# A change to a kernel

A Trainium2 kernel in Tile. Each change is traced through the code before it is run; then its result is given, and at the end why.

## The inputs

From the reference program:

~~~python
D_MODEL = 2048
BATCH = 1
SEQ = 256
DEPTH = 1
MIX_WIDTH = D_MODEL
DIFF_WIDTH = MIX_WIDTH // 2
MLA_WIDTH = MIX_WIDTH - DIFF_WIDTH
DH_DIFF = 64
DV_DIFF = 2 * DH_DIFF
H_DIFF = DIFF_WIDTH // DV_DIFF
QK_NOPE = 128
QK_ROPE = 64
QK_HEAD = QK_NOPE + QK_ROPE
V_MLA = 128
H_MLA = MLA_WIDTH // V_MLA
Q_LORA = 512
KV_LORA = 256
ROPE_THETA = 10000.0
D_FF = ((8 * D_MODEL + 3 * 256 - 1) // (3 * 256)) * 256
REL_BUCKETS = 32
REL_MAX_DIST = 128
Q_BLOCK = 128
EPS = 1e-6
Q_DIFF_COLS = H_DIFF * 2 * DH_DIFF
K_DIFF_COLS = H_DIFF * 2 * DH_DIFF
V_DIFF_COLS = H_DIFF * DV_DIFF
IN_COLS = Q_DIFF_COLS + K_DIFF_COLS + V_DIFF_COLS + Q_LORA + KV_LORA + QK_ROPE
MIX_WIDTH_2 = D_MODEL
GROUP_WIDTH = MIX_WIDTH_2 // 4
HEAD_DIM = 128
N_HEADS_PER_MIXER = GROUP_WIDTH // HEAD_DIM
CHUNK = 128
SHORT_CONV = 3
CONFORMER_CONV = 31
POOL_WINDOWS = (2, 4, 8, 16)
POOL_GROUP = GROUP_WIDTH // len(POOL_WINDOWS)
D_FF_2 = ((8 * D_MODEL // 3 + 255) // 256) * 256
PLE_DIM = 256
def setup_inputs(seed=0):
    out = dict(first_inputs(seed))
    for name, value in second_inputs(seed + 1).items():
        if name != "x":
            out[name + "_2"] = value
    return out
def setup_inputs(seed=0):
    import zlib
    import numpy as np
    out = dict(_drawn_inputs(seed))
    spreads = {}
    factors = {'g_norm1': 8.0,
     'g_q_diff': 8.0,
     'g_k_diff': 8.0,
     'lambda_vecs': 8.0,
     'g_subln': 24.021,
     'g_q_a': 8.0,
     'g_kv_a': 8.0,
     'g_q_mla': 8.0,
     'g_k_mla': 8.0,
     'g_norm2': 7.48,
     'sgu_ln_g_2': 49.6,
     'sgu_ln_b_2': 200.0,
     'sgu_b_2': 37.192,
     'cf_conv_b_2': 86.373,
     'cf_ln_g_2': 200.0,
     'cf_ln_b_2': 200.0,
     'norm_ple_g_2': 200.0,
     'norm_mix_g_2': 5.242,
     'pool_w_2': 3.689,
     'pool_scale_2': 8.0,
     'norm_ffn_g_2': 8.0,
     'p_2': 8.0,
     'w_ple_gate_2': 8.0,
     'w_ple_proj_2': 8.0}
    for name, (base, spread) in spreads.items():
        noise = np.random.default_rng([zlib.crc32(name.encode()), seed]).standard_normal(out[name].shape)
        drawn = base * np.exp(spread * noise) if base else spread * noise
        out[name] = __import__('jax').numpy.asarray(drawn.astype(out[name].dtype))
    for name, factor in factors.items():
        out[name] = (out[name] * factor).astype(out[name].dtype)
    return out
~~~

## The kernel

This version passes the check below. Parts that the changes do not touch are left out, as marked.

~~~python
import math
from contextlib import ExitStack
import numpy as np
import concourse.bass as bass
import concourse.tile as tile
from concourse import mybir
from concourse.masks import make_identity
F32 = mybir.dt.float32
F32R = mybir.dt.float32r
AF = mybir.ActivationFunctionType
ALU = mybir.AluOpType
AX = mybir.AxisListType
P = 128
D = 2048
NT = 2
S = 256
KD = D // P
# ... lines 18 to 21 left out
COLS = {}
def _cols_spec():
# ... lines 24 to 30 stand in the diff
        COLS[n] = (o, w)
        o += w
    return o
# ... lines 34 to 40 stand in the diff
            tc.tile_pool(name=name, bufs=bufs, **({"space": space} if space else {}))
        )
        self.const = pool("const", 1)
# ... lines 44 to 56 stand in the diff
    def nm(self, s):
        self.n += 1
        return f"{s}_{self.n}"
    def blk(self, shape=(P, 512), dt=F32, name="b"):
# ... lines 61 to 89 stand in the diff
                    self.streams.remove(st)
                    break
    def finish(self, st):
        for _ in st[0]:
            pass
        if st in self.streams:
            self.streams.remove(st)
    def col(self, name, j=0, n=1):
        o, _ = COLS[name]
        return self.cols[:, o + j:o + j + n]
# ... lines 100 to 102 left out
    def wload(self, ap, kk, w):
        nc = self.nc
        raw = self.rawp.tile([P, kk * w], F32, tag="raw", name=self.nm("raw"))
        nc.sync.dma_start(out=raw, in_=ap)
        return raw
# ... lines 108 to 114 left out
    def wtiles(self, ap, kk, w):
        raw = self.wload(ap, kk, w)
        per = 1024 // w
        for k0 in range(0, kk, per):
            n = min(per, kk - k0)
            hi, lo = self.wsplit(raw, k0 * w, n * w)
            for i in range(n):
                yield hi[:, i * w:(i + 1) * w], lo[:, i * w:(i + 1) * w]
    def mm(self, ps, x, wt, cuts, first, last):
        nc = self.nc
        (xh, xl), (wh, wl) = x, wt
        for t in range(NT):
            s = slice(t * P, (t + 1) * P)
            for j, (xx, ww) in enumerate(((xh, wh), (xh, wl), (xl, wh))):
                for c, (o, w) in enumerate(cuts):
                    nc.tensor.matmul(
                        ps[t][c][:, :w], xx[:, s], ww[:, o:o + w],
                        start=(first and j == 0), stop=(last and j == 2),
                    )
    def banks(self, n):
        a = [[None] * n for _ in range(NT)]
        for t in range(NT):
            for c in range(n):
                a[t][c] = self.acc()
        return a
# ... lines 140 to 142 left out
    def kb(pairs, k):
        h, l = pairs[k // 2]
        return h[:, k % 2, :], l[:, k % 2, :]
    def split_plain(self, src, name):
        nc = self.nc
        h, l = self.pair(name)
        v = src.rearrange("p (k s) -> p k s", k=2)
        nc.scalar.copy(h, v)
        nc.vector.tensor_tensor(out=l, in0=v, in1=h.bitcast(F32), op=ALU.subtract)
        return h, l
    def split_scaled(self, src, cols, name):
        nc = self.nc
        h, l = self.pair(name)
        v = src.rearrange("p (k s) -> p k s", k=2)
        for i in range(2):
            nc.scalar.activation(out=h[:, i, :], in_=v[:, i, :], func=AF.Copy, scale=cols[i])
            nc.vector.scalar_tensor_tensor(
                out=l[:, i, :], in0=v[:, i, :], scalar=cols[i], in1=h[:, i, :].bitcast(F32),
# ... lines 161 to 169 stand in the diff
    def rsq(self, ss, n, w, name="r"):
        nc = self.nc
# ... lines 172 to 176 left out
    def setup(self):
# ... lines 178 to 181 left out
        for t in range(NT):
            for c in range(4):
                self.x[t][c] = self.blk(name=f"x{t}{c}")
                nc.scalar.dma_start(out=self.x[t][c], in_=d["x"][t * P:(t + 1) * P, c * 512:(c + 1) * 512])
        self.ident = self.const.tile([P, P], F32, name="ident")
        make_identity(nc, self.ident)
        self.ones = self.const.tile([P, P], F32, name="ones")
        nc.vector.memset(self.ones, 1.0)
        self.mhalf = self.const.tile([P, 16], F32, name="mhalf")
        nc.vector.memset(self.mhalf, -0.5)
        self.cact = self.const.tile([P, 16], F32, name="cact")
        nc.scalar.activation(out=self.cact, in_=self.col("c", 0, 16), func=AF.Silu)
        self.A = [self.const.tile([P, 16], F32, name=f"A{i}") for i in range(2)]
        self.B = [self.const.tile([P, 16], F32, name=f"B{i}") for i in range(2)]
        self.gt = [[None] * 4 for _ in range(2)]
    def setup_late(self):
        nc, d = self.nc, self.d
        self.rows = self.const.tile([P, NROWS], F32, name="rows")
# ... lines 200 to 214 left out
        self.gqk_d = self.const.tile([P, 1], F32, name="gqk_d")
# ... lines 216 to 218 left out
        self.gsub = self.const.tile([P, 1], F32, name="gsub")
        nc.vector.tensor_scalar(out=self.gsub, in0=self.col("gsub"), scalar1=1.0 - LI, scalar2=None, op0=ALU.mult)
        self.rt = {}
        for nme, g in (("q", "gqpe"), ("k", "gkpe")):
            tt = self.const.tile([P, NT, 4, 32], F32, name=f"rt{nme}")
            gr = self.row(g).rearrange("p (a d) -> p a d", a=2)
            for t in range(NT):
                for i, (cs, half) in enumerate(((0, 0), (1, 1), (0, 1), (1, 0))):
                    nc.gpsimd.tensor_tensor(out=tt[:, t, i, :], in0=self.trig[:, t, cs, :], in1=gr[:, half, :], op=ALU.mult)
            self.rt[nme] = tt
        rb = self.blk(name="rb")
# ... lines 230 to 266 stand in the diff
            nc.vector.tensor_tensor(out=self.B[i][:, sl], in0=ps[:, 0:4], in1=bc[:, 0:4], op=ALU.add)
            nc.vector.tensor_tensor(out=sc, in0=ps[:, 4:8], in1=bc[:, 4:8], op=ALU.add)
# ... lines 269 to 271 left out
        else:
            i, j = (0, sec - 4) if sec < 6 else (1, sec - 10)
            for c in range(2):
# ... lines 275 to 282 stand in the diff
                self.gt[i][2 * j + c] = g
        yield
    def run(self, gen, n=None):
        if n is None:
            for _ in gen:
                pass
        else:
            for _ in range(n):
                next(gen, None)
    def row_stats(self, x):
        nc = self.nc
        ss = self.small(NT * 4, "ss")
# ... lines 295 to 298 left out
    def sumsq(self, a, dst):
        j = self.blk(name="junk")
        self.nc.scalar.activation(out=j, in_=a, func=AF.Square, accum_out=dst)
    def rstd(self, ss):
# ... lines 303 to 321 stand in the diff
            o = self.blk(name="xs")
# ... lines 323 to 335 stand in the diff
        for c in range(4):
            xs = self.scaled_chunk(self.x, r, c)
            for j in range(2):
                ps = self.tpair(xs, 2 * j)
# ... lines 340 to 431 stand in the diff
            self.sumsq_w(pa[t][1], 256, ss[:, 2 + t:3 + t])
        m = self.small(4, "ma")
        nc.vector.tensor_scalar(out=m[:, 0:2], in0=ss[:, 0:2], scalar1=1.0 / 512, scalar2=EPS, op0=ALU.mult, op1=ALU.add)
        nc.vector.tensor_scalar(out=m[:, 2:4], in0=ss[:, 2:4], scalar1=1.0 / 256, scalar2=EPS, op0=ALU.mult, op1=ALU.add)
        self.ra = self.small(4, "ra")
        nc.gpsimd.tensor_tensor(out=self.ra, in0=m, in1=self.mhalf[:, :4], op=ALU.pow)
# ... lines 438 to 447 stand in the diff
            raw = pa[t][1][:, 256:320]
            self.sumsq_w(raw, 64, self.sskpe[:, t:t + 1])
            o = self.smallp.tile([P, 64], F32, tag="kpe", name=self.nm("kpe"), bufs=2)
# ... lines 451 to 456 stand in the diff
    def rope(self, out, in_, which, t, nh):
# ... lines 458 to 475 left out
    def scale_groups(self, out, a, r, n):
        w = a.shape[-1] // n
        self.nc.vector.tensor_tensor(
# ... lines 479 to 488 stand in the diff
                self.head_ss(pr[t][c], 8, ss)
                r = self.rsq(ss, 64, 8)
                self.scale_groups(pr[t][c], pr[t][c], r, 8)
                yield
            for j in range(2):
                ps = self.tpair([pr[0][c], pr[1][c]], 2 * j)
                o = self.blk((P, 2, S), F32, "dT")
                v = ps.rearrange("p (k s) -> p k s", k=2)
                if scale is not None:
                    nc.scalar.activation(out=o, in_=v, func=AF.Copy, scale=scale)
# ... lines 499 to 502 left out
    def mla_proj(self):
        nc, d = self.nc, self.d
        self.kn, self.vm = [[None] * 2 for _ in range(NT)], [[None] * 2 for _ in range(NT)]
        self.qn, self.qp = [[None] * 2 for _ in range(NT)], [[None] for _ in range(NT)]
        def into(dst, col):
            def evac(t, c, ps):
# ... lines 509 to 518 stand in the diff
        kp = []
        for t in range(NT):
            ss = self.small(8, "ssk")
# ... lines 522 to 534 left out
        qp = []
# ... lines 536 to 550 left out
        self.knT, self.qnT, self.kpT, self.qpT = [], [], [], []
        for c in range(2):
            for j in range(2):
                for src, dst, sc in ((self.kn, self.knT, None), (self.qn, self.qnT, self.gqk_n)):
                    ps = self.tpair([src[0][c], src[1][c]], 2 * j)
# ... lines 556 to 598 stand in the diff
            e = softmax(*u)
            yield
            if last:
                yield from tail(*last)
            last = (u, e)
        yield from tail(*last)
    def diff_attention(self):
        nc = self.nc
        units = [(t, 2 * g + hh) for g in range(2) for t in range(NT) for hh in range(2)]
        bias = {u: self.bias(*u) for u in units[:2]}
        def softmax(g, qt, hh):
            hp = 2 * g + hh
            q = slice(qt * P, (qt + 1) * P)
            i = units.index((qt, hp))
# ... lines 613 to 619 stand in the diff
                    nc.tensor.matmul(
                        psl[c][:, j * S:(j + 1) * S], self.qdT[hp][rows, j, q], self.kdT[hp][rows, j, :],
                        start=True, stop=True,
                    )
            L = [self.blk(name="L") for _ in range(2)]
            mx = self.small(4, "mx")
# ... lines 626 to 649 left out
        self.amix, on = [], []
        def final(g, qt, po):
            ss = self.small(4, "sso")
            self.head_ss(po, 4, ss)
            r = self.rsq(ss, P, 4)
            o = self.blk(name="an")
            self.scale_groups(o, po, r, 4)
# ... lines 657 to 665 stand in the diff
        def softmax(g, qt, hh):
            hp = 2 * g + hh
            q = slice(qt * P, (qt + 1) * P)
# ... lines 669 to 687 stand in the diff
        def final(g, qt, po):
            rs = self.small(4, "rsm")
            nc.vector.reciprocal(out=rs, in_=sums.pop((g, qt)))
            o = self.blk(name="bn")
            self.scale_groups(o, po, rs, 4)
# ... lines 693 to 701 stand in the diff
        for s in range(2):
            ps = self.banks(2)
            for a, (jw, jx) in enumerate(ks):
                for i, wt in enumerate(self.wtiles(w[s, jw], 2, 1024)):
                    self.mm(ps, self.kb(pairs, 2 * jx + i), wt, self.TWO, a == 0 and i == 0, a == n - 1 and i == 1)
                    self.tick()
            for c in range(2):
                for t in range(NT):
                    evac(t, 2 * s + c, ps[t][c])
                if after:
                    after(2 * s + c)
# ... lines 713 to 718 stand in the diff
        return evac
    def add_plain(self, t, c, ps):
        self.nc.vector.tensor_tensor(out=self.x[t][c], in0=self.x[t][c], in1=ps, op=ALU.add)
    def next_h(self, gname):
        ss = self.small(NT * 4, "ssn")
        pairs = []
        def after(c):
            xs = [self.x[t][c] for t in range(NT)]
# ... lines 727 to 758 left out
    def second_mixers(self, pairs, r):
        nc, d = self.nc, self.d
        w = d["win2"]
        def slab(s):
            ps = self.banks(2)
            for j in range(8):
                for i, wt in enumerate(self.wtiles(w[s, j], 2, 1024)):
                    k = 2 * j + i
                    self.mm(ps, self.kb(pairs, k), wt, self.TWO, k == 0, k == KD - 1)
            return ps
# ... lines 769 to 771 left out
        nc.gpsimd.affine_select(out=wsg, in_=wsg, pattern=[[0, 4], [1, P]], compare_op=ALU.is_ge, fill=0.0, base=0, channel_multiplier=-1)
# ... lines 773 to 782 left out
        ps = slab(0)
        cfin = self.adap.tile([P, 4, 30 + S], F32, tag="ada", name="cfin")
        nc.gpsimd.memset(cfin[:, :, 0:30], 0.0)
        toks = []
# ... lines 787 to 803 left out
                        nc.vector.tensor_scalar(out=o, in0=src, scalar1=wcol, scalar2=self.col("cfb", b), op0=ALU.mult, op1=ALU.add)
# ... lines 805 to 816 left out
        ps = slab_conv(1)
        us, vs = [], []
# ... lines 819 to 824 left out
        for t in range(NT):
            v = vs[t]
            mv = self.small(8, "mv")
            for h in range(4):
                st = self.small(6, "bst")
# ... lines 830 to 836 left out
            for h in range(4):
                s = v[:, h * P:(h + 1) * P]
# ... lines 839 to 845 stand in the diff
                s = slice(h * P, (h + 1) * P)
                nc.vector.scalar_tensor_tensor(out=us[t][:, s], in0=sp[:, s], scalar=self.col("sgub", h), in1=us[t][:, s], op0=ALU.add, op1=ALU.mult)
        oa = [self.split_plain(self.tpair(us, 2 * j), "oa") for j in range(2)]
        ps = slab_conv(2)
        scin = self.adap.tile([P, 4, 2 + S], F32, tag="ada", name="scin")
        nc.gpsimd.memset(scin[:, :, 0:2], 0.0)
        toks = []
# ... lines 853 to 864 left out
            nc.vector.tensor_scalar(out=o, in0=scin[:, b, 0:S], scalar1=self.col("sc", 3 * b), scalar2=None, op0=ALU.mult)
            for k in (1, 2):
                nc.vector.scalar_tensor_tensor(out=o, in0=scin[:, b, k:k + S], scalar=self.col("sc", 3 * b + k), in1=o, op0=ALU.mult, op1=ALU.add)
        ps = slab_conv(3)
        self.run(cv)
        toks, zd = [], []
        for t in range(NT):
# ... lines 872 to 875 left out
            nc.scalar.activation(out=b, in_=ps[t][0], func=AF.Copy, scale=rc(t))
# ... lines 877 to 883 stand in the diff
                nc.tensor.matmul(pp[:, b * S:(b + 1) * S], zd[0][:, gs], pt[g][:, 0, :], start=True, stop=False)
# ... lines 885 to 891 stand in the diff
            od.append(self.split_scaled(pq, [self.col("psc", 2 * j + b) for b in range(2)], "od"))
        ob = []
        for j in range(2):
            tp = self.tpair(toks, 2 * j)
# ... lines 896 to 900 left out
        toks = []
# ... lines 902 to 925 left out
    def build(self, ctx):
# ... lines 927 to 943 stand in the diff
        mix = self.second_mixers(pairs, r)
        after, fin = self.next_h("gf2")
        self.dense(d["wout2"], mix, [(a, a) for a in range(8)], self.add_plain, after)
        pairs, r = fin()
        after, fin = self.next_h("gp2")
        self.ffn(pairs, r, d["wgu2"], d["wdn2"], self.add_plain, after)
        pairs, r = fin()
# ... lines 951 to 955 left out
        pp = [[None] * 4 for _ in range(NT)]
# ... lines 957 to 963 left out
        ss = self.small(NT * 4, "ss5")
# ... lines 965 to 977 left out
def _tiles(w, slabs, kk=2):
    k = w.shape[0] // (kk * P)
    out = []
    for cols in slabs:
        a = np.concatenate([w[:, o:o + n] for o, n in cols], axis=1)
        out.append(a.reshape(k, kk, P, -1).transpose(0, 2, 1, 3).reshape(k, P, -1))
    return np.ascontiguousarray(np.stack(out))
# ... lines 985 to 1007 left out
def _layout(i):
# ... lines 1009 to 1012 left out
    parts = {
# ... lines 1014 to 1018 left out
        "sc": f["sc_conv_w_2"][0].T.reshape(4, P, 3).transpose(1, 0, 2).reshape(P, 12),
# ... lines 1020 to 1025 stand in the diff
    a["rows"] = np.concatenate([
        f["g_q_mla"][0][128:], f["g_k_mla"][0][128:], f["lambda_vecs"][0].ravel(),
# ... lines 1028 to 1034 left out
    sec = []
    for base in (0, 3):
        sec += [[((base + 0) * D + 512 * q, 512), ((base + 1) * D + 512 * q, 512)] for q in range(4)]
        sec += [[((base + 2) * D + 1024 * j, 1024)] for j in range(2)]
# ... lines 1039 to 1048 stand in the diff
    a["wqp"] = _tiles(pe, [[(0, 512)]], 4)[0]
    a["wkvb"] = _tiles(f["w_kv_b"][0], [[(256 * h, 128) for h in range(8)], [(256 * h + 128, 128) for h in range(8)]])[:, 0]
    full = [[(0, 1024)], [(1024, 1024)]]
    a["wout"] = _tiles(f["w_out"][0], full)
# ... lines 1053 to 1083 left out
~~~

## The check

Each version is built for the chip and then run in the instruction-level simulator with its race detector on. The run must end, and the outputs must be finite and agree with the reference within bounds. A version can fail by a data race, a semaphore race, a deadlock, NaN or inf, wrong values, a read of memory that it has not written, or a refusal by the build. The simulator fills memory that was never written with NaN and refuses most reads of bytes that still belong to an earlier tile. Tile gives a tile its slot at its first write; tiles of one tag take their slots in the order in which the code first writes them, while other ready work may be reordered; a deadlock over slots is found when the kernel is built.

## Change 1, to the kernel above

~~~diff
--- before.py
+++ after.py
@@ -24,7 +24,7 @@
     spec = [
         ("c", 16), ("g1", 16), ("g2", 16), ("gm2", 16), ("gf2", 16), ("gp2", 16),
         ("gqa", 4), ("gkva", 2), ("gqd", 1), ("gkd", 1), ("gsub", 1), ("gqn", 1), ("gkn", 1),
-        ("sc", 12), ("cf", 124), ("cfb", 4), ("cfg", 4), ("cfbeta", 4), ("psc", 4), ("sgub", 4), ("bada", 64),
+        ("sc", 12), ("cf", 124), ("cfb", 4), ("cfg", 4), ("cfbeta", 4), ("psc", 4), ("sgub", 4), ("bada", 64), ("sel", 2),
     ]
     o = 0
     for n, w in spec:
@@ -34,7 +34,18 @@
 NCOLS = _cols_spec()
 ROWS = {"gqpe": (0, 64), "gkpe": (64, 64), "lv": (128, 256)}
 NROWS = 384
+SPLIT = [('v0','v1')]*4
+HP = None
+PE_TILES = [(1, 3, 5, 7), (), (), ()] + [(1, 3, 5, 7)] * 6 + [(), ()]
+GATE_Q = 0
+R_NXT, R_GATE, R_MLA, R_ADA, R_ATT = 0.18, [0.05, 0.05, 0.05, 0.1], 0.5, [0.25, 0.22], 2.8
 class Builder:
+    def urgent(self, gen):
+        while True:
+            with self.tc.high_priority(HP):
+                if next(gen, "end") == "end":
+                    return
+            yield
     def __init__(self, ctx, tc, d, out):
         self.tc, self.nc, self.d, self.out = tc, tc.nc, d, out
         pool = lambda name, bufs, space=None: ctx.enter_context(
@@ -44,13 +55,13 @@
         self.rawp = pool("raw", 4)
         self.hip = pool("hi", 4)
         self.lop = pool("lo", 4)
-        self.blkp = pool("blk", 61)
+        self.blkp = pool("blk", 63)
         self.smallp = pool("small", 48)
         psum = bass.MemoryType.PSUM
-        self.accp, self.lgp = pool("acc", 4, psum), pool("lg", 2, psum)
-        self.msp = [pool("ms", 1, psum), pool("po", 1, psum)]
-        self.shared = False
-        self.nbank = self.nms = 0
+        self.bankp = [pool(f"bank{i}", 1, psum) for i in range(8)]
+        self.roles = {"acc": [0, 1, 2, 4, 5], "ms": [6, 7], "ada": [3],
+                      "dlg": [4, 5], "dtp": [6], "dpo": [7], "mlg": [0], "mtp": [1], "mpo": [2]}
+        self.turn = {}
         self.streams = []
         self.dramp = pool("dr", 1, bass.MemoryType.DRAM)
         self.n = 0
@@ -61,29 +72,21 @@
         return self.blkp.tile(list(shape), dt, tag="blk", name=self.nm(name))
     def small(self, w, name="s"):
         return self.smallp.tile([P, w], F32, tag="small", name=self.nm(name))
-    def share(self, on):
-        self.shared, self.nbank, self.nms = on, 0, 0
-    def acc(self, name="a"):
-        i = self.nbank
-        self.nbank += 1
-        if self.shared or i % 6 < 4:
-            return self.accp.tile([P, 512], F32, tag="acc", name=self.nm(name))
-        return self.lg(name)
-    def lg(self, name="l"):
-        return self.lgp.tile([P, 512], F32, tag="lg", name=self.nm(name))
-    def ms(self, name="m"):
-        i = 0 if self.shared else self.nms % 2
-        self.nms += 1
-        return self.msp[i].tile([P, 512], F32, tag=("ms", "po")[i], name=self.nm(name))
-    def po(self, name="p"):
-        return self.msp[1].tile([P, 512], F32, tag="po", name=self.nm(name))
+    def bank(self, role):
+        banks = self.roles[role]
+        i = self.turn[role] = (self.turn.get(role, -1) + 1) % len(banks)
+        return self.bankp[banks[i]].tile([P, 512], F32, tag="bank", name=self.nm(role))
+    def acc(self):
+        return self.bank("acc")
+    def ms(self):
+        return self.bank("ms")
     def stream(self, gen, rate):
         st = [gen, rate, 0.0]
         self.streams.append(st)
         return st
-    def tick(self):
+    def tick(self, us=2.6):
         for st in list(self.streams):
-            st[2] += st[1]
+            st[2] += st[1] * us
             while st[2] >= 1.0:
                 st[2] -= 1.0
                 if next(st[0], "end") == "end":
@@ -161,9 +164,9 @@
                 op0=ALU.mult, op1=ALU.subtract,
             )
         return h, l
-    def transposes(self, srcs):
-        nc = self.nc
-        ps = self.ms("tp")
+    def transposes(self, srcs, role="ms"):
+        nc = self.nc
+        ps = self.bank(role)
         for i, a in enumerate(srcs):
             nc.tensor.transpose(ps[:, i * P:(i + 1) * P], a, self.ident)
         return ps
@@ -230,37 +233,60 @@
         nc.sync.dma_start(out=rb[0:32, 0:8], in_=d["rel_bias"])
         oh = self.blk(name="oh")
         nc.sync.dma_start(out=oh[0:32, :], in_=d["onehot"])
-        ps = self.ms("tb")
+        ps = self.ms()
         nc.tensor.matmul(ps[0:8, :], rb[0:32, 0:8], oh[0:32, :], start=True, stop=True)
         tb = self.blk(name="tb")
         nc.vector.tensor_copy(tb[0:8, :], ps[0:8, :])
-        self.scr = self.dramp.tile([8, P, 512], F32, name="scr")
-        nc.sync.dma_start(out=self.scr, in_=tb[0:8, :].unsqueeze(1).to_broadcast([8, P, 512]))
+        self.scr = self.dramp.tile([8, 512], F32, name="scr")
+        nc.sync.dma_start(out=self.scr, in_=tb[0:8, :])
     def bias(self, t, hp):
         b = self.blk((P, 2, S), F32, "bias")
         scr = self.scr
-        src = bass.AP(scr.tensor, scr.offset + 2 * hp * P * 512 + 255 - P * t, [[511, P], [P * 512, 2], [1, S]])
+        src = bass.AP(scr.tensor, scr.offset + 2 * hp * 512 + 255 - P * t, [[-1, P], [512, 2], [1, S]])
         self.nc.sync.dma_start(out=b, in_=src)
         return b
     def ada(self, sec):
         nc, d = self.nc, self.d
-        acc = self.adap.tile([P, 1144], F32, tag="ada", name=self.nm("ada"))[:, 0:1024]
+        on_pe = PE_TILES[sec]
+        acc = tail = None
+        if len(on_pe) < 8:
+            acc = self.adap.tile([P, 1144], F32, tag="ada", name=self.nm("ada"))[:, 0:1024]
+        if on_pe:
+            ps = self.bank("ada")
+        first = True
         for j in range(8):
             raw = self.wload(d["w_ada"][sec, j], 2, 1024)
             for i in range(2):
                 k = 2 * j + i
+                if j in on_pe:
+                    for h in range(2):
+                        o = 32 * (2 * i + h)
+                        nc.tensor.matmul(
+                            ps[o:o + 32, :], self.cact[:, k:k + 1].to_broadcast([P, 32]), raw[:, i * 1024 + h * 512:i * 1024 + h * 512 + 512],
+                            start=(j == on_pe[0]), stop=(j == on_pe[-1]), tile_position=(0, o),
+                        )
+                    continue
                 w = raw[:, i * 1024:(i + 1) * 1024]
-                if k == 0:
-                    nc.vector.tensor_scalar(out=acc, in0=w, scalar1=self.cact[:, 0:1], scalar2=None, op0=ALU.mult)
+                if first:
+                    nc.vector.tensor_scalar(out=acc, in0=w, scalar1=self.cact[:, k:k + 1], scalar2=None, op0=ALU.mult)
+                    first = False
                 else:
                     nc.vector.scalar_tensor_tensor(out=acc, in0=w, scalar=self.cact[:, k:k + 1], in1=acc, op0=ALU.mult, op1=ALU.add)
             yield
+        if on_pe:
+            tail = self.blk(name="at")
+            nc.scalar.copy(tail, ps)
+        parts = lambda o, n, rhs: [(x, y) for x, y in (
+            (acc is not None and acc[:, o:o + n], self.ones), (tail is not None and tail[:, o % 512:o % 512 + n], rhs(o // 512)),
+        ) if x is not False]
         if sec in (0, 1, 2, 3, 6, 7, 8, 9):
             i, q = (0, sec) if sec < 4 else (1, sec - 6)
             g = "g1" if i == 0 else "g2"
-            ps = self.ms("adc")
+            ps = self.ms()
             for b in range(8):
-                nc.tensor.matmul(ps[:, b:b + 1], acc[:, b * P:(b + 1) * P], self.ones[:, 0:1], start=True, stop=True)
+                pp = parts(b * P, P, lambda h: self.col("sel", h))
+                for n, (x, y) in enumerate(pp):
+                    nc.tensor.matmul(ps[:, b:b + 1], x, y[:, 0:1], start=(n == 0), stop=(n == len(pp) - 1))
             sl = slice(4 * q, 4 * q + 4)
             bc = self.col("bada", 32 * i + 8 * q, 8)
             sc = self.small(4, "sc")
@@ -275,8 +301,9 @@
                 br = self.blk(name="br")
                 o = (2 * i + j) * 1024 + c * 512
                 nc.sync.dma_start(out=br[0:1, :], in_=d["b_gate"][:, o:o + 512])
-                ps = self.ms("adr")
-                nc.tensor.matmul(ps, self.ones, acc[:, c * 512:(c + 1) * 512], start=True, stop=False)
+                ps = self.ms()
+                for n, (x, y) in enumerate(parts(c * 512, 512, lambda h: self.col("sel", h).to_broadcast([P, P]))):
+                    nc.tensor.matmul(ps, y, x, start=(n == 0), stop=False)
                 nc.tensor.matmul(ps, self.ones[0:1, :], br[0:1, :], start=False, stop=True)
                 g = self.blk(name="gt")
                 nc.scalar.copy(g, ps)
@@ -303,19 +330,23 @@
         s2 = self.small(NT, "s2")
         self.nc.vector.reduce_sum(out=s2, in_=ss.rearrange("p (t c) -> p t c", t=NT), axis=AX.X)
         return self.rsq(s2, D, NT)
-    def affine_pair(self, src, i, j, name):
-        nc = self.nc
+    def affine(self, src, i, j):
         f = self.blk((P, 2, S), F32, "hf")
         v = src.rearrange("p (k s) -> p k s", k=2)
         for b in range(2):
             k = 2 * j + b
-            nc.scalar.activation(
+            self.nc.scalar.activation(
                 out=f[:, b, :], in_=v[:, b, :], func=AF.Identity, scale=self.A[i][:, k:k + 1], bias=self.B[i][:, k:k + 1]
             )
+        return f
+    def affine_pair(self, src, i, j, name):
+        f = self.affine(src, i, j)
+        return self.split_of(f, name)
+    def split_of(self, f, name):
         h, l = self.pair(name)
-        nc.scalar.copy(h, f)
-        nc.vector.tensor_tensor(out=l, in0=f, in1=h.bitcast(F32), op=ALU.subtract)
-        return f, (h, l)
+        self.nc.scalar.copy(h, f)
+        self.nc.vector.tensor_tensor(out=l, in0=f, in1=h.bitcast(F32), op=ALU.subtract)
+        return h, l
     def scaled_chunk(self, x, r, c):
         xs = []
         for t in range(NT):
@@ -323,13 +354,10 @@
             self.nc.vector.tensor_scalar(out=o, in0=x[t][c], scalar1=r[:, t:t + 1], scalar2=None, op0=ALU.mult)
             xs.append(o)
         return xs
-    def tpair(self, toks, j):
-        return self.transposes([toks[t][:, (j + b) * P:(j + b + 1) * P] for b in range(2) for t in range(NT)])
+    def tpair(self, toks, j, role="ms"):
+        return self.transposes([toks[t][:, (j + b) * P:(j + b + 1) * P] for b in range(2) for t in range(NT)], role)
     def phase_in(self):
         nc, d = self.nc, self.d
-        ad = [self.ada(s) for s in range(12)]
-        self.ad = ad
-        self.run(ad[0])
         ss = self.row_stats(self.x)
         r = self.rstd(ss)
         xT = []
@@ -340,92 +368,86 @@
                 o = self.blk(name="xT")
                 nc.scalar.copy(o, ps)
                 xT.append(o)
-        cuts = [(0, 512), (512, 448), (960, 512)]
-        ps = self.banks(3)
-        h1 = []
-        for q in range(4):
-            f = []
-            for j in range(2):
-                ff, hl = self.affine_pair(xT[2 * q + j], 0, 2 * q + j, "h1")
-                f.append(ff)
-                h1.append(hl)
-            for i in range(4):
-                k = 4 * q + i
-                raw = self.wload(d["win_p"][k], 1, 1472)
-                for t in range(NT):
-                    for c, (o, w) in enumerate(cuts):
-                        nc.tensor.matmul(
-                            ps[t][c][:, :w], f[i // 2][:, i % 2, t * P:(t + 1) * P], raw[:, o:o + w],
-                            start=(k == 0), stop=(k == KD - 1),
-                        )
-                if q < 3:
-                    self.run(ad[q + 1], 2)
-            if q < 3:
-                self.run(ad[q + 1])
-        self.vd = [[self.blk(name="v") for _ in range(2)] for _ in range(NT)]
-        self.pa = [[self.blk(name="pa") for _ in range(2)] for _ in range(NT)]
-        for c in range(2):
-            for t in range(NT):
-                nc.scalar.copy(self.pa[t][c][:, :cuts[c][1]], ps[t][c][:, :cuts[c][1]])
-        for t in range(NT):
-            nc.vector.tensor_copy(self.vd[t][0], ps[t][2])
-            nc.vector.tensor_copy(self.vd[t][1][:, 0:P], self.pa[t][1][:, 320:448])
-        return h1
-    def phase_rest(self, h1):
-        nc, d = self.nc, self.d
-        def chain(gens):
+        ad = self.ad = [self.ada(s) for s in range(12)]
+        self.run(ad[0])
+        def chain(*gens):
             for g in gens:
                 yield from g
-        self.share(True)
-        ada = self.stream(chain(self.ad[4:10]), 0.4)
-        self.setup_late()
-        prep = self.stream(self.mla_prep(), 1)
-        q = [[self.blk(name="q") for _ in range(2)] for _ in range(NT)]
-        k = [[self.blk(name="k") for _ in range(2)] for _ in range(NT)]
-        def into(dst):
-            def evac(t, c, ps):
-                nc.scalar.copy(dst[t][c], ps)
-            return evac
-        self.slab(d["win_q"], 2, 1024, h1, range(8), into(q))
-        self.finish(prep)
-        self.mla_proj()
-        prep = self.stream(self.mla_norms(), 1.4)
-        pq = self.stream(self.diff_T(q, self.gqk_d, "qdT"), 0.5)
-        self.slab(d["win_k"], 2, 1024, h1, range(8), into(k))
-        self.finish(prep)
-        self.finish(pq)
-        pk = self.stream(self.diff_T(k, None, "kdT"), 1)
-        mla = self.stream(self.latent_attention(), 1.2)
-        self.slab(d["win_v"], 4, 384, h1, range(4), lambda t, c, ps: nc.scalar.copy(self.vd[t][1][:, P:], ps[:, :384]))
-        self.finish(pk)
-        self.finish(mla)
-        ada[1] = 0.9
-        dif = self.stream(self.diff_attention(), 1.6)
-        self.dense(d["wout"], self.bmix, [(4 + a, a) for a in range(4)], self.add_gated(0))
-        self.finish(dif)
+        names = ["a0", "a1", "q0", "q1", "k0", "k1", "v0", "v1"]
+        self.pr = {n: [self.blk(name=n) for _ in range(NT)] for n in names}
+        for q in range(4):
+            f = [self.affine(xT[2 * q + j], 0, 2 * q + j) for j in range(2)]
+            parts = [self.split_of(a, "h1") for a in f] if SPLIT[q] else None
+            if q < 3:
+                nxt = self.stream(ad[q + 1], R_NXT)
+            if q == GATE_Q:
+                self.gates = self.stream(chain(*ad[6:10], *ad[4:6]), 0)
+            if q >= GATE_Q:
+                self.gates[1] = R_GATE[q]
+            if q == 1:
+                self.setup_late()
+            for n in names:
+                w = 320 if n == "a1" else 512
+                ps = [self.acc() for _ in range(NT)]
+                if n in SPLIT[q]:
+                    for k, wt in enumerate(self.wtiles(d["win_" + n][q], 4, w)):
+                        self.mm([[p] for p in ps], self.kb(parts, k), wt, [(0, w)], k == 0, k == 3)
+                        self.tick(1.3)
+                else:
+                    raw = self.wload(d["win_" + n][q], 4, w)
+                    for k in range(4):
+                        for t in range(NT):
+                            nc.tensor.matmul(
+                                ps[t][:, :w], f[k // 2][:, k % 2, t * P:(t + 1) * P], raw[:, k * w:(k + 1) * w],
+                                start=(k == 0), stop=(k == 3),
+                            )
+                        self.tick(1.72 * w / 512)
+                for t in range(NT):
+                    o = self.pr[n][t][:, :w]
+                    if q == 0:
+                        nc.scalar.copy(o, ps[t][:, :w])
+                    else:
+                        nc.vector.tensor_tensor(out=o, in0=ps[t][:, :w], in1=o, op=ALU.add)
+                if q == 3:
+                    if n == "a1":
+                        prep = self.stream(self.urgent(self.mla_prep()), 1.0)
+                    if n == "q0":
+                        self.finish(prep)
+                        self.mla_proj()
+                        self.stream(self.urgent(self.mla_norms()), R_MLA)
+                    if n == "q1":
+                        self.stream(self.urgent(self.diff_T("q", self.gqk_d)), 0.5)
+                    if n == "k1":
+                        self.stream(self.urgent(self.diff_T("k", None)), 0.6)
+            if q < 3:
+                self.finish(nxt)
+        for st in [st for st in self.streams if st is not self.gates]:
+            self.finish(st)
+    def phase_rest(self):
+        nc, d = self.nc, self.d
+        ada = self.gates
+        ada[1] = R_ADA[0]
+        both = [self.urgent(self.latent_attention()), self.urgent(self.diff_attention())]
+        while both:
+            for g in list(both):
+                if next(g, "end") == "end":
+                    both.remove(g)
+            self.tick(R_ATT)
         ss = self.small(NT * 4, "ss2")
         def after(c):
             for t in range(NT):
                 self.sumsq(self.x[t][c], ss[:, t * 4 + c:t * 4 + c + 1])
-        self.dense(d["wout"], self.amix, [(a, a) for a in range(4)], self.add_gated(0), after)
+        ada[1] = R_ADA[1]
+        self.dense(d["wout"], self.amix + self.bmix, [(a, a) for a in range(8)], self.add_gated(0), after)
         self.finish(ada)
-        self.share(False)
+        self.roles["acc"] = [0, 1, 2, 3, 4, 5]
         return ss
-    def slab(self, w, kk, width, pairs, ks, evac):
-        cuts = [(o, min(512, width - o)) for o in range(0, width, 512)]
-        ps = self.banks(len(cuts))
-        n = len(ks) * kk
-        for a in ks:
-            for i, wt in enumerate(self.wtiles(w[a], kk, width)):
-                k = a * kk + i
-                self.mm(ps, self.kb(pairs, k), wt, cuts, k == 0, k == n - 1)
-                self.tick()
-        for c in range(len(cuts)):
-            for t in range(NT):
-                evac(t, c, ps[t][c])
+    def finish_all(self):
+        while self.streams:
+            self.finish(self.streams[0])
     def mla_prep(self):
         nc = self.nc
-        pa = self.pa
+        pa = [[self.pr["a0"][t], self.pr["a1"][t]] for t in range(NT)]
         ss = self.small(4, "ssa")
         for t in range(NT):
             self.sumsq_w(pa[t][0], 512, ss[:, t:t + 1])
@@ -438,10 +460,10 @@
         self.cqT = []
         for j in range(2):
             ps = self.tpair([pa[0][0], pa[1][0]], 2 * j)
-            self.cqT.append(self.split_scaled(ps, [self.col("gqa", 2 * j + b) for b in range(2)], "cq"))
+            self.cqT.append(self.gained(ps, "gqa", 2 * j))
             yield
         ps = self.tpair([pa[0][1], pa[1][1]], 0)
-        self.ckvT = [self.split_scaled(ps, [self.col("gkva", b) for b in range(2)], "ckv")]
+        self.ckvT = [self.gained(ps, "gkva", 0)]
         yield
         self.kpe, self.sskpe = [], self.small(2, "sskpe")
         for t in range(NT):
@@ -451,6 +473,11 @@
             self.rope(o.unsqueeze(1), raw.unsqueeze(1), "k", t, 1)
             self.kpe.append(o)
             yield
+    def gained(self, ps, g, j):
+        o = self.blk((P, 2, S), F32, "gn")
+        for b in range(2):
+            self.nc.scalar.activation(out=o[:, b, :], in_=ps[:, b * S:(b + 1) * S], func=AF.Copy, scale=self.col(g, j + b))
+        return o
     def sumsq_w(self, a, w, dst):
         j = self.blk(name="junk")
         self.nc.scalar.activation(out=j[:, :w], in_=a[:, :w], func=AF.Square, accum_out=dst)
@@ -479,10 +506,11 @@
             out=out.rearrange("p (h d) -> p h d", h=n), in0=a.rearrange("p (h d) -> p h d", h=n),
             in1=r.unsqueeze(2).to_broadcast([P, n, w]), op=ALU.mult,
         )
-    def diff_T(self, pr, scale, dst):
-        nc = self.nc
+    def diff_T(self, n, scale):
+        nc = self.nc
+        pr = [[self.pr[n + str(c)][t] for c in range(2)] for t in range(NT)]
         out = []
-        setattr(self, dst, out)
+        setattr(self, n + "dT", out)
         for c in range(2):
             for t in range(NT):
                 ss = self.small(8, "ssd")
@@ -509,10 +537,27 @@
                 dst[t][c] = self.blk(name="kv")
                 nc.scalar.activation(out=dst[t][c], in_=ps, func=AF.Copy, scale=self.ra[:, col + t:col + t + 1])
             return evac
-        self.slab(d["wkvb"][0:1], 2, 1024, self.ckvT, range(1), into(self.kn, 2))
-        self.slab(d["wqn"], 2, 1024, self.cqT, range(2), into(self.qn, 0))
-        self.slab(d["wkvb"][1:2], 2, 1024, self.ckvT, range(1), into(self.vm, 2))
-        self.slab(d["wqp"], 4, 512, self.cqT, range(1), into(self.qp, 0))
+        for w, kk, width, x, dst, col in (
+            (d["wkvb"][0:1], 2, 1024, self.ckvT, self.kn, 2), (d["wqn"], 2, 1024, self.cqT, self.qn, 0),
+            (d["wkvb"][1:2], 2, 1024, self.ckvT, self.vm, 2), (d["wqp"], 4, 512, self.cqT, self.qp, 0),
+        ):
+            n = width // 512
+            ps = self.banks(n)
+            for a in range(w.shape[0]):
+                raw = self.wload(w[a], kk, width)
+                for i in range(kk):
+                    k = a * kk + i
+                    for t in range(NT):
+                        for c in range(n):
+                            o = i * width + c * 512
+                            nc.tensor.matmul(
+                                ps[t][c], x[k // 2][:, k % 2, t * P:(t + 1) * P], raw[:, o:o + 512],
+                                start=(k == 0), stop=(k == w.shape[0] * kk - 1),
+                            )
+                    self.tick(1.72 * n)
+            for c in range(n):
+                for t in range(NT):
+                    into(dst, col)(t, c, ps[t][c])
         self.qp = [q[0] for q in self.qp]
     def mla_norms(self):
         nc = self.nc
@@ -556,43 +601,47 @@
                     o = self.blk((P, 2, S), F32, "nT")
                     v = ps.rearrange("p (k s) -> p k s", k=2)
                     if sc is None:
-                        nc.vector.tensor_copy(o, v)
+                        nc.scalar.copy(o, v)
                     else:
                         nc.scalar.activation(out=o, in_=v, func=AF.Copy, scale=sc)
                     dst.append(o)
                     yield
         for j in range(2):
-            for src, dst, sc in ((kp, self.kpT, None), (qp, self.qpT, 192 ** -0.5)):
-                ps = self.tpair(src, 2 * j)
+            o = self.blk((P, 2, S), F32, "pT")
+            nc.scalar.copy(o, self.tpair(kp, 2 * j).rearrange("p (k s) -> p k s", k=2))
+            self.kpT.append(o)
+            yield
+        for j in range(2):
+            ps = self.tpair(qp, 2 * j)
+            for b in range(2):
                 o = self.blk((P, 2, S), F32, "pT")
-                v = ps.rearrange("p (k s) -> p k s", k=2)
-                if sc is None:
-                    nc.vector.tensor_copy(o, v)
-                else:
-                    nc.scalar.activation(out=o, in_=v, func=AF.Copy, scale=sc)
-                dst.append(o)
-                yield
-    def aT(self, e):
-        ps = self.transposes([e[j][:, kt * P:(kt + 1) * P] for j in range(2) for kt in range(2)])
+                nc.gpsimd.memset(o, 0.0)
+                for h in range(2):
+                    rows = slice(64 * h, 64 * h + 64)
+                    nc.scalar.activation(out=o[rows, h, :], in_=ps[rows, b * S:(b + 1) * S], func=AF.Copy, scale=192 ** -0.5)
+                self.qpT.append(o)
+            yield
+    def aT(self, e, role):
+        ps = self.transposes([e[j][:, kt * P:(kt + 1) * P] for j in range(2) for kt in range(2)], role)
         o = self.blk((P, 2, 2, P), F32, "aT")
-        self.nc.vector.tensor_copy(o, ps.rearrange("p (j k q) -> p j k q", j=2, k=2))
+        self.nc.scalar.copy(o, ps.rearrange("p (j k q) -> p j k q", j=2, k=2))
         return o
-    def attention(self, softmax, values, final):
-        nc = self.nc
+    def attention(self, softmax, values, final, kind):
+        nc = self.nc
+        po = [None]
         def tail(u, e):
             g, qt, hh = u
             if hh == 0:
-                self.cur_po = self.po()
-            po = self.cur_po
-            at = self.aT(e)
+                po[0] = self.bank(kind + "po")
+            at = self.aT(e, kind + "tp")
             yield
             for j in range(2):
                 h = 4 * g + 2 * hh + j
                 hs = slice((h % 4) * P, (h % 4 + 1) * P)
                 for kt in range(2):
-                    nc.tensor.matmul(po[:, hs], at[:, j, kt, :], values[kt][h // 4][:, hs], start=(kt == 0), stop=(kt == 1))
+                    nc.tensor.matmul(po[0][:, hs], at[:, j, kt, :], values[kt][h // 4][:, hs], start=(kt == 0), stop=(kt == 1))
             if hh == 1:
-                final(g, qt, po)
+                final(g, qt, po[0])
             yield
         last = None
         for u in [(g, qt, hh) for g in range(2) for qt in range(NT) for hh in range(2)]:
@@ -613,7 +662,7 @@
             if i + 2 < len(units):
                 bias[units[i + 2]] = self.bias(*units[i + 2])
             b = bias.pop((qt, hp))
-            psl = [self.lg() for _ in range(2)]
+            psl = [self.bank("dlg") for _ in range(2)]
             for j in range(2):
                 for c in range(2):
                     rows = slice(64 * c, 64 * c + 64)
@@ -657,9 +706,10 @@
             on.append(o)
             if qt == 1:
                 for j in range(2):
-                    self.amix.append(self.split_scaled(self.tpair(on, 2 * j), [self.gsub, self.gsub], "mx"))
+                    self.amix.append(self.split_scaled(self.tpair(on, 2 * j, "dtp"), [self.gsub, self.gsub], "mx"))
                 on.clear()
-        yield from self.attention(softmax, self.vd, final)
+        vd = [[self.pr["v0"][t], self.pr["v1"][t]] for t in range(NT)]
+        yield from self.attention(softmax, vd, final, "d")
     def latent_attention(self):
         nc = self.nc
         sums = {}
@@ -669,19 +719,18 @@
             if hh == 0:
                 sums[g, qt] = self.small(4, "smm")
             sm = sums[g, qt]
-            psl = [self.lg() for _ in range(2)]
+            ps = self.bank("mlg")
             for j in range(2):
-                nc.tensor.matmul(psl[j][:, :S], self.qnT[hp][:, j, q], self.knT[hp][:, j, :], start=True, stop=False)
-            for j in range(2):
-                rows = slice(64 * j, 64 * j + 64)
-                nc.tensor.matmul(psl[j][:, :S], self.qpT[hp // 2][rows, hp % 2, q], self.kpT[hp // 2][rows, hp % 2, :], start=False, stop=True)
+                o = ps[:, j * S:(j + 1) * S]
+                nc.tensor.matmul(o, self.qnT[hp][:, j, q], self.knT[hp][:, j, :], start=True, stop=False)
+                nc.tensor.matmul(o, self.qpT[hp][:, j, q], self.kpT[hp // 2][:, hp % 2, :], start=False, stop=True)
             nm = self.small(2, "nmm")
+            nc.vector.tensor_reduce(out=nm, in_=ps.rearrange("p (j k) -> p j k", j=2), op=ALU.max, axis=AX.X, negate=True)
             e = self.blk(name="e")
             es = [e[:, j * S:(j + 1) * S] for j in range(2)]
             for j in range(2):
-                nc.vector.tensor_reduce(out=nm[:, j:j + 1], in_=psl[j][:, :S], op=ALU.max, axis=AX.X, negate=True)
                 nc.scalar.activation(
-                    out=es[j], in_=psl[j][:, :S], func=AF.Exp, bias=nm[:, j:j + 1], accum_out=sm[:, 2 * hh + j:2 * hh + j + 1],
+                    out=es[j], in_=ps[:, j * S:(j + 1) * S], func=AF.Exp, bias=nm[:, j:j + 1], accum_out=sm[:, 2 * hh + j:2 * hh + j + 1],
                 )
             return es
         self.bmix, on = [], []
@@ -693,9 +742,9 @@
             on.append(o)
             if qt == 1:
                 for j in range(2):
-                    self.bmix.append(self.split_plain(self.tpair(on, 2 * j), "mx"))
+                    self.bmix.append(self.split_plain(self.tpair(on, 2 * j, "mtp"), "mx"))
                 on.clear()
-        yield from self.attention(softmax, self.vm, final)
+        yield from self.attention(softmax, self.vm, final, "m")
     TWO = [(0, 512), (512, 512)]
     def dense(self, w, pairs, ks, evac, after=None):
         n = len(ks)
@@ -713,6 +762,8 @@
     def add_gated(self, i):
         nc = self.nc
         def evac(t, c, ps):
+            while self.gt[i][c] is None:
+                next(self.gates[0])
             tmp = self.blk(name="gx")
             nc.vector.tensor_tensor(out=tmp, in0=ps, in1=self.gt[i][c], op=ALU.mult)
             nc.vector.tensor_tensor(out=self.x[t][c], in0=self.x[t][c], in1=tmp, op=ALU.add)
@@ -839,7 +890,7 @@
                 nc.vector.tensor_scalar(out=s, in0=s, scalar1=mv[:, 2 * h:2 * h + 1], scalar2=rs[:, h:h + 1], op0=ALU.subtract, op1=ALU.mult)
             nc.vector.tensor_tensor(out=v, in0=v, in1=lng, op=ALU.mult)
             nc.vector.tensor_tensor(out=v, in0=v, in1=lnb, op=ALU.add)
-            sp = self.ms("sp")
+            sp = self.ms()
             for h in range(4):
                 nc.tensor.matmul(sp[:, h * P:(h + 1) * P], wsg[:, h, :], v[:, h * P:(h + 1) * P], start=True, stop=True)
             for h in range(4):
@@ -877,7 +928,7 @@
             toks.append(b)
         od = []
         for j in range(2):
-            pp = self.ms("pl")
+            pp = self.ms()
             for b in range(2):
                 g = 2 * j + b
                 gs = slice(g * P, (g + 1) * P)
@@ -885,7 +936,7 @@
                 nc.tensor.matmul(pp[:, b * S + P:(b + 1) * S], zd[1][:, gs], pt[g][:, 1, P:], start=False, stop=True)
             po = self.blk((P, 2, S), F32, "po")
             nc.scalar.copy(po, pp.rearrange("p (k s) -> p k s", k=2))
-            pq = self.ms("pq")
+            pq = self.ms()
             for b in range(2):
                 g = 2 * j + b
                 nc.tensor.matmul(pq[:, b * S:(b + 1) * S], pw[:, g, :], po[:, b, :], start=True, stop=True)
@@ -927,17 +978,18 @@
         nc, d, tc = self.nc, self.d, self.tc
         self.adap = ctx.enter_context(tc.tile_pool(name="adap", bufs=2))
         self.setup()
-        ss = self.phase_rest(self.phase_in())
+        self.phase_in()
+        ss = self.phase_rest()
         r = self.rstd(ss)
         h2 = []
         for c in range(4):
             xs = self.scaled_chunk(self.x, r, c)
             for j in range(2):
-                h2.append(self.affine_pair(self.tpair(xs, 2 * j), 1, 2 * c + j, "h2")[1])
+                h2.append(self.affine_pair(self.tpair(xs, 2 * j), 1, 2 * c + j, "h2"))
         def gates():
             yield from self.ad[10]
             yield from self.ad[11]
-        self.stream(gates(), 0.2)
+        self.gates = self.stream(gates(), 0.08)
         after, fin = self.next_h("gm2")
         self.ffn(h2, None, d["wgu"], d["wdn"], self.add_gated(1), after)
         pairs, r = fin()
@@ -1020,6 +1072,7 @@
         "cf": f["cf_conv_w_2"][0].T.reshape(4, P, 31).transpose(1, 0, 2).reshape(P, 124),
         "cfb": colT(f["cf_conv_b_2"][0]), "cfg": colT(f["cf_ln_g_2"][0]), "cfbeta": colT(f["cf_ln_b_2"][0]),
         "psc": colT(f["pool_scale_2"][0]), "sgub": f["sgu_b_2"][0].T,
+        "sel": np.stack([(np.arange(P) % 64 == 32 * h).astype(np.float32) for h in range(2)], axis=1),
         "bada": f["b_ada"][0].reshape(2, 3, 4, 4, P)[:, 0:2].transpose(4, 0, 2, 1, 3).reshape(P, 64),
     }
     a["cols"] = np.concatenate([parts[n] for n in COLS], axis=1)
@@ -1039,10 +1092,9 @@
     a["w_ada"] = _tiles(f["w_ada"][0], sec)
     a["b_gate"] = np.concatenate([f["b_ada"][0][(2 + 3 * i) * D:(3 + 3 * i) * D] for i in range(2)]).reshape(1, 2 * D)
     w = f["w_in"][0]
-    a["win_p"] = _tiles(w, [[(3072, 832), (2560, 128), (2048, 512)]], 1)[0]
-    a["win_q"] = _tiles(w, [[(0, 1024)]])[0]
-    a["win_k"] = _tiles(w, [[(1024, 1024)]])[0]
-    a["win_v"] = _tiles(w, [[(2688, 384)]], 4)[0]
+    for n, o, cw in (("q0", 0, 512), ("q1", 512, 512), ("k0", 1024, 512), ("k1", 1536, 512),
+                     ("v0", 2048, 512), ("v1", 2560, 512), ("a0", 3072, 512), ("a1", 3584, 320)):
+        a["win_" + n] = _tiles(w, [[(o, cw)]], 4)[0]
     qb = f["w_q_b"][0]
     a["wqn"] = _tiles(qb, [[(192 * h, 128) for h in range(8)]])[0]
     pe = np.concatenate([qb[:, 192 * h + 128:192 * h + 192] for h in range(8)], axis=1)
~~~

### Trace

1. Hunks, in order.
- `COLS`: adds a `sel` column pair; constants `SPLIT`, `PE_TILES`, rates; `urgent` wraps generators in `high_priority`.
- Pools: `blk` 61 to 63 slots; PSUM becomes eight one-bank pools with roles; `bank`, `acc`, `ms`, `tick(us)`.
- `transposes`/`tpair` take a role.
- `setup_late`: `scr` shrinks from `[8, P, 512]` to `[8, 512]`; `bias` reads it with `[[-1, P], [512, 2], [1, S]]`.
- `ada`: tiles 1, 3, 5, 7 go to TensorE column tiles in bank 3, then `tail` and `sel` matmuls.
- `affine`, `split_of`; `phase_in` rewritten, with `self.pr` accumulated in SBUF; `phase_rest` interleaves both attentions.
- `mla_prep`, `gained`, `diff_T`, `mla_proj`: unsplit fp32 operands.
- `mla_norms`: zero-padded `qpT`; attention banks by role; `add_gated` drains `gates`.
- `build` and layout: `win_*` slabs, `sel`.

2. SBUF space. Each `blk` slot is 512 x 4 = 2048 bytes, so the pool grows 4096 bytes per partition. `cols` grows 8 bytes. `raw` stays at most `4*512*4` = 8192 bytes. The printed pools give raw 32768, hi and lo 16384 each if their tiles are 1024 fp32 wide, blk 129024 and adap 2 x 4576 = 9152, together 203712. `const` and the `small` padding are left out, so the total cannot be formed.

3. `bias` addressing. The old element was `2hp*P*512 + 255 - Pt + 511p + j*P*512 + s`, over identical rows of 512, which is column `255 - Pt - p + s`. The new one is `2hp*512 + 255 - Pt - p + 512j + s`, the same column of head `2hp+j`. For t=1, p=127, s=0 the column is 0. For t=0, p=0, s=255 it is 510. For hp=3, j=1 the largest index is 3584+510 = 4094 < 4096. Bounds and values hold. `scr` is written whole by `dma_start(out=self.scr, in_=tb[0:8, :])` at q=1.

4. Is the operand legal? Dimension 0 of the DRAM source now steps -1, and it pairs with the 128 partitions of `b`. The old form spent a 128-fold broadcast into DRAM to keep a positive step of 511. The Trainium skill does not say whether a DMA accepts a negative outer step. It is the only operand in the change of a kind that the printed code used nowhere before, and nothing printed closes the question.

5. `ada` on TensorE. Section 0: j=1 writes `ps[0:32]`, `[32:64]`, `[64:96]`, `[96:128]` with `start=True`; j=7 stops. The Trainium skill, "PSUM — Partial Sum Buffer", states that a first matmul clears the bits only on the quadrants it writes, so the four groups are independent. `tile_position=(0, o)` equals the output's start partition. All 128 partitions are written before `nc.scalar.copy(tail, ps)`.

6. `sel`. Quadrants hold (i0,h0), (i0,h1), (i1,h0), (i1,h1). `p % 64 == 32*h` picks partitions 0 and 64 for h=0, and 32 and 96 for h=1, summing both i. For b=5, o=640: `tail[:, 128:256]` with `rhs(1)`, correct. `acc` starts at j=0 through `first`. For sections with `()`, `tail` is None and `parts` yields `acc` alone. Each column group starts and stops before the next begins. The sums match.

7. Bank 3 has one slot. Section 0 completes before the loop; sections 1 to 3 use no PE tiles; the chain 6,7,8,9,4,5 runs serially; 10 and 11 use none. `acc` takes bank 3 only after `self.finish(ada)`. No second tile contends.

8. `adap` has two slots. `ad[0]` is released after its final matmuls; then `nxt` and the gates section hold one each. `finish(nxt)` emits the readers before the next section writes. Two live tiles at most.

9. Do `A[0]`, `B[0]` exist before `affine`? Quarter q reads columns 4q..4q+3, written by `ad[q]`, finished at the end of q-1. `finish` on an exhausted generator is harmless. `A[1]` is complete through `finish(ada)` before `h2`.

10. `acc` rotation over [0,1,2,4,5]. Each name takes two banks and evacuates them at once. `mla_proj` takes four of five distinct banks, all earlier ones having emitted readers. Streams running inside ticks take only `ms` banks 6/7 and bank 3, and each `tpair` is evacuated before its `yield`. `dense` in `phase_rest` takes four of five in the same way.

11. Order at q=3. `mla_prep` starts after a1 is final; `finish(prep)` precedes `mla_proj`, which needs `ra`, `cqT`, `ckvT`. `diff_T("q")` starts after q1, `diff_T("k")` after k1, and all are finished before attention. For a1 only columns `:320` are written; the reads are `:256`, `256:320`, and `tpair(..., 0)` on columns 0..255. Nothing unwritten is read.

12. Shared banks during attention. `dtp`=6 and `dpo`=7 are also `ms`, which the gates stream takes inside `tick(R_ATT)`. A gate section finishing while `dpo` is open would write bank 7 before the `po` readers are emitted: TensorE would then wait behind its own later matmuls. `po` is allocated at hh=0 but first written one step later, and read in `final` at hh=1, three steps on. An `ms` tile on bank 7 in that window waits for release; the scheduler can run the later ready PV matmuls first, since other ready work may be reordered, and those matmuls do not depend on the gate section. A slot cycle is possible only through `blk` exhaustion, not certain.

13. Latent softmax. `ps` in bank 0: j=0 starts and stops on columns 0..255, then j=1 starts on 256..511; the clear touches bits, not data, and group 0 is already closed. `qpT[hp]`, hp = 2j+b, holds head h on rows 64h..64h+63 and zeros elsewhere from the memset, so contracting 128 rows against `kpT[hp//2][:, hp%2, :]` selects head h. Correct.

14. `blk` peak. At attention: x 8, v 4, qdT/kdT 8, knT/qnT 8, vm 4, kpT 2, qpT 4, plus gates and temporaries near 15, about 55 of 63. At q=3: x 8, pr 16, f and parts up to 6, cq/ckv 3, kn/qn/vm/qp 14, transposed copies growing as sources die. This is close but under.

15. `wout`: `amix + bmix` against tiles 0..7 matches the old pairing. `add_gated` pulls `gates` until `gt[i][c]` exists. Plain fp32 matmuls replace split ones without loss.

16. Weighing. Values, bounds and PSUM groups close on printed lines. Left open are the negative outer step in `bias` (step 4), the 4096 extra SBUF bytes (step 2), and a possible slot cycle (steps 12, 14). The first two would act at build on every schedule and so rank first. The forecast is a build refusal, most likely at the `bias` DMA, with a pass as the next likeliest result.

Verdict before the run: the build refuses it (chance of passing: 36 in 100).

### Result

The version deadlocked.

~~~text
DeadlockException: Deadlock detected!
Tile mlg_514_1982 (needed by I-1983, InstMatmult from kernel.py::725) is waiting for a slot of tag 'bank' of pool 'bank0' (bufs=1); all of that tag's slots are held by mlg_487_1895.
Tile dlg_518_1994 (needed by I-1996, InstMatmult from kernel.py::669) is waiting for a slot of tag 'bank' of pool 'bank4' (bufs=1); all of that tag's slots are held by dlg_491_1907.
Tile dlg_519_1995 (needed by I-1997, InstMatmult from kernel.py::669) is waiting for a slot of tag 'bank' of pool 'bank5' (bufs=1); all of that tag's slots are held by dlg_492_1908.
Tile ms_484_1873 (needed by I-1874, InstMatmult from kernel.py::289) is waiting for a slot of tag 'bank' of pool 'bank7' (bufs=1); all of that tag's slots are held by dpo_480_1855.
Tile ada_611_2329 (needed by I-2333, InstTensorScalarPtr from kernel.py::271) is waiting for a slot of tag 'ada' of pool 'adap' (bufs=2); all of that tag's slots are held by ada_292_1232, ada_499_1934.
Tile ada_612_2330 (needed by I-2359, InstMatmult from kernel.py::264) is waiting for a slot of tag 'bank' of pool 'bank3' (bufs=1); all of that tag's slots are held by ada_500_1935.
Tile raw_664_2510 (needed by I-2511, InstDMACopy from kernel.py::109) is waiting for a slot of tag 'raw' of pool 'raw' (bufs=4); all of that tag's slots are held by raw_613_2331, raw_621_2357, raw_639_2416, raw_640_2428.
If the tiles on a line above must be live at the same time, raise bufs= for their tag or give some of them another tag.
  line 1133, in kernel: nc = _program({n: a.shape for n, a in arrays.items()})
  line 1126, in _program: with tile.TileContext(nc) as tc:
~~~

## Trying a fix

The message's fourth line has `ms_484` waiting for `bank7`, held by `dpo_480`. `ms` alternates over banks 6 and 7, so a gate section run by `self.tick(R_ATT)` can draw bank 7 while `dpo` is open across yields. The column section's `sc = self.small(4, "sc")` is first written from that `ms` tile, and the later `mx` and `nmm` tiles share tag `small`, so they must follow it. Without them `dlg_491`, `dlg_492` and `mlg_487` keep their banks, and the hh=1 softmax that `dpo_480` needs for `final` cannot finish. Step 12 named the window but missed that order. The repair must keep `ms` off bank 7 during attention. Bank 6 suits: `dtp` tiles are evacuated before each yield.

~~~diff
--- before.py
+++ after.py
@@ -428,4 +428,5 @@
         ada = self.gates
         ada[1] = R_ADA[0]
+        self.roles["ms"] = [6]
         both = [self.urgent(self.latent_attention()), self.urgent(self.diff_attention())]
         while both:
@@ -434,4 +435,5 @@
                     both.remove(g)
             self.tick(R_ATT)
+        self.roles["ms"] = [6, 7]
         ss = self.small(NT * 4, "ss2")
         def after(c):
~~~

During attention bank 7 belongs to `dpo` alone, and each `ms` or `dtp` tile on bank 6 is read before its generator yields, so program order satisfies every one-slot bank. Both banks return to `ms` for the output projection. No space is added. The remaining risk is a fault that the deadlock hid: a `blk` peak near 58 of 63 by a rough count, or the negative step in `bias`. A pass is more likely than not. Chance of passing: 77 in 100.

The patched version was refused by the build.

~~~text
ValueError: I-1766: neuron-cc cannot compile the DMA traced at kernel.py:246. Its source access pattern on scr_602 is [[-1, 128], [512, 2], [1, 256]] ([step, count] in elements, after Bass reshaped it to match the other side), starting at element 255. Dim 0 has a step of -1, and only a later dim may step backwards through DRAM. Issue one DMA for each step of dim 0, or copy in forward order and reorder afterwards (a matmul with a flipped identity reverses the partitions of finite values).
  line 1136, in kernel: r = run_bass_kernel_spmd(nc, [{f"in_{n}_dram": a for n, a in arrays.items()}], core_ids=[0])
~~~

### A second try, on top of the first

The first fault is gone: the kernel is now scheduled, and a refusal that the deadlock hid shows. The message names the source of the DMA in `bias`, `[[-1, 128], [512, 2], [1, 256]]` on `scr_602` from element 255, and says that dimension 0 may not step backwards through DRAM. The change shrank `scr` to `[8, 512]`, one row a head; with no copy per partition, partition p could be shifted only by a step of -1. Step 4 had singled this operand out. The repair must give a forward step with the same columns: over 128 equal rows of 512 a step of 511 lands on row p, column `255 - P*t - p + s`. That restores the lines at fault and needs neither 128 DMAs nor a flip after each load.

~~~diff
--- before.py
+++ after.py
@@ -238,10 +238,10 @@
         tb = self.blk(name="tb")
         nc.vector.tensor_copy(tb[0:8, :], ps[0:8, :])
-        self.scr = self.dramp.tile([8, 512], F32, name="scr")
-        nc.sync.dma_start(out=self.scr, in_=tb[0:8, :])
+        self.scr = self.dramp.tile([8, P, 512], F32, name="scr")
+        nc.sync.dma_start(out=self.scr, in_=tb[0:8, :].unsqueeze(1).to_broadcast([8, P, 512]))
     def bias(self, t, hp):
         b = self.blk((P, 2, S), F32, "bias")
         scr = self.scr
-        src = bass.AP(scr.tensor, scr.offset + 2 * hp * 512 + 255 - P * t, [[-1, P], [512, 2], [1, S]])
+        src = bass.AP(scr.tensor, scr.offset + 2 * hp * P * 512 + 255 - P * t, [[511, P], [P * 512, 2], [1, S]])
         self.nc.sync.dma_start(out=b, in_=src)
         return b
~~~

The three lines are those of the version that passed, and every step of the source is positive. Columns run from 0 to 510 inside a row of 512, and the last row read lies inside head 7, so bounds hold. SBUF and PSUM are untouched; only the DRAM tile grows back to `[8, P, 512]`. What remains is a fault in values or races that the refusal hid, for instance in the column tiles of `ada`. A pass is likely. Chance of passing: 84 in 100.

The patched version passed the check.

The runs confirm both repairs: the first ended the deadlock, the second the build refusal; the patched version was not run on a chip. The patch cures both, giving up bank 7 for `ms` during attention and the smaller `scr`. By the same argument bank 1, which `mtp` empties within a step, should serve too. The first try's last link is wrong: `attention` calls the hh=1 softmax before `dpo_480` is opened, and `dlg_491`, named later, belongs to the next unit. What keeps `final` waiting is the hh=1 `aT`, a `blk` tile that must follow the latent `e`, whose `Exp` needs `nmm`; `sso` in `final` is also a `small` tile that must follow `sc`. That `mx` holds `dlg_491` rests on left-out lines. "only by a step of -1" is too strong: the message also offers a forward copy, reordered afterwards.

## Why change 1 failed

The rule that decides the deadlock stands with the check: tiles of one tag are first written in code order, so `sc`, whose first write reads the waiting `ms_484`, holds back every later tile of tag `small`. Before the change, `i = 0 if self.shared` kept `ms` off the `po` pool. The second rule is the build's: the first dimension of a DRAM source may not step backwards; a row for every partition had kept that step positive.

On a chip. The build stops while the instructions are being ordered, so no program exists and nothing reaches a chip.

The trace in hindsight. Step 12 found the window and then dismissed it: "those matmuls do not depend on the gate section. A slot cycle is possible only through `blk` exhaustion". It assumed that data dependences alone limit reordering. By slot order the hh=1 matmuls, through `aT`, and `final`, the reader that releases the bank, both follow the gate section's `sc`. The message names no `blk` wait.

Step 4 was right to suspect the negative step, and the forecast of a refusal at the `bias` DMA came true once the deadlock no longer hid it; the patched version is back to a step of 511. Its claim that this was the only operand of a kind not used before is too strong: the new matmuls in `ada` take `.to_broadcast` views as stationary operands, which no matmul in the printed earlier code does.

Step 16 ranked the first two points ahead because they would act at build on every schedule; a deadlock over slots is found at build too, and here it came first.

To carry over. When a change lets two roles share a slot, as a one-slot PSUM bank here, and one tile stays open across `yield`s, check whether an interleaved stream can claim that slot inside the window. Then check whether the steps up to the open tile's last read first write, or wait for, a tile of a tag of which the waiting stream, earlier in the code, writes a tile that depends on that slot. Check the sign of the first step of every DRAM access pattern as well.
